# A change to a kernel

A Trainium2 kernel in raw Bass. Each change is traced through the code before it is run; then its result is given, and at the end why.

## The inputs

From the reference program:

~~~python
D_MODEL = 1024
BATCH = 1
SEQ = 512
DEPTH = 1
D_MIX = D_MODEL
D_REC = D_MIX // 2
D_ATT = D_MIX - D_REC
N_LRU_BLOCKS = 8
LRU_BLOCK = D_REC // N_LRU_BLOCKS
LRU_C = 8.0
CONV_WIDTH = 4
HEAD_DIM = 64
N_HEADS = D_ATT // HEAD_DIM
DILATED_PATTERNS = ((128, 1), (512, 4), (2048, 16))
ROPE_THETA = 10000.0
NORM_EPS = 1e-6
NEG_INF = -1e30
D_IN_PROJ = 2 * D_REC + 4 * D_ATT
SPLIT_IDX = (D_REC, 2 * D_REC, 2 * D_REC + D_ATT, 2 * D_REC + 2 * D_ATT, 2 * D_REC + 3 * D_ATT)
GRID_W = 64
CTX_LEN = 256
N_BRANCH = 3
BRANCH_WIDTH = D_MODEL // 2
POOL_WINDOWS = (2, 4, 8, 16)
POOL_GROUPS = len(POOL_WINDOWS)
POOL_GROUP_DIM = BRANCH_WIDTH // POOL_GROUPS
DIFF_HEAD_DIM = 64
DIFF_HEADS = BRANCH_WIDTH // (2 * DIFF_HEAD_DIM)
DIFF_V_DIM = 2 * DIFF_HEAD_DIM
DIFF_QK_WIDTH = DIFF_HEADS * 2 * DIFF_HEAD_DIM
DIFF_V_WIDTH = DIFF_HEADS * DIFF_V_DIM
ROPE_AXIS_FREQS = DIFF_HEAD_DIM // 4
Q_BLOCK = 128
RWKV_HEAD = 64
RWKV_HEADS = BRANCH_WIDTH // RWKV_HEAD
DECAY_LORA = 64
def setup_inputs(seed=0):
    out = dict(first_inputs(seed))
    for name, value in second_inputs(seed + 1).items():
        if name != "x":
            out[name + "_2"] = value
    return out
def setup_inputs(seed=0):
    import zlib
    import numpy as np
    out = dict(_drawn_inputs(seed))
    spreads = {}
    factors = {'conv_b': 3.531,
     'b_rg_a': 8.0,
     'b_rg_x': 8.0,
     'norm1_g_2': 4.24,
     'norm2_g_2': 3.234,
     'pool_scale_2': 3.405,
     'q_norm_g_2': 8.0,
     'k_norm_g_2': 8.0,
     'lambda_qk_2': 4.548,
     'subln_g_2': 27.596,
     'decay_w2_2': 6.55,
     'aaa_a0_2': 2.711,
     'aaa_a2_2': 3.628,
     'k_k_2': 22.417,
     'k_a_2': 3.399,
     'gn_w_2': 43.028,
     'gn_b_2': 64.0}
    for name, (base, spread) in spreads.items():
        noise = np.random.default_rng([zlib.crc32(name.encode()), seed]).standard_normal(out[name].shape)
        drawn = base * np.exp(spread * noise) if base else spread * noise
        out[name] = jnp.asarray(drawn.astype(out[name].dtype))
    for name, factor in factors.items():
        out[name] = (out[name] * factor).astype(out[name].dtype)
    return out
~~~

## The kernel

This version passes the check below. Parts that the changes do not touch are left out, as marked.

~~~python
import math
from contextlib import ExitStack
import numpy as np
import concourse.bass as bass
from concourse import mybir
F = mybir.dt.float32
I32 = mybir.dt.int32
U32 = mybir.dt.uint32
ALU = mybir.AluOpType
ACT = mybir.ActivationFunctionType
AX = mybir.AxisListType.X
D = 1024
S = 512
CTX = 256
NP = 16
NO = 8
NB = NP + NO
ROUND = 12582912.0
KAPPA = math.exp(-0.5)
EPS = 1e-6
# ... lines 21 to 27 stand in the diff
    ("k_a", 4), ("r_k", 4), ("pscale", 4), ("b_mod", 16), ("npre", 8),
]
COLS = {}
_o = 0
# ... lines 32 to 35 left out
CONST_SPEC = [
    ("ident", 128), ("ones", 128), ("blk64", 128), ("perm1", 128), ("perm2", 128), ("tri", 128),
    ("selp", 36), ("invf", 1), ("sgn", 1), ("iota32", 32), ("grp32", 32), ("iota128", 128), ("ind", 32), ("pick", 3),
]
MASK_SPEC = [("lm0", 6 * 64), ("lm1", 6 * 64), ("si0", 128), ("si1", 128), ("rs0", 512), ("rs1", 512), ("id64", 64), ("rest", 448)]
ROPE_SPEC = [("cos2", 512), ("sin2", 512), ("cnt", 2048)]
# ... lines 42 to 47 left out
CONSTS, NCONST = offsets(CONST_SPEC)
# ... lines 49 to 60 left out
    def up(self, *name):
        self.n += 16
        self.at[name] = self.n
        return self.sem, 16
    def __getitem__(self, name):
        return self.sem, self.at.get(name if isinstance(name, tuple) else (name,), 0)
class Line:
# ... lines 68 to 72 left out
    def wait_ge(self, *tokens):
        for sem, value in tokens:
            if value > self.seen.get(id(sem), 0):
                self.seen[id(sem)] = value
                self.e.wait_ge(sem, value)
    def then_inc(self, *name):
        if not self.chain:
            self.ins.then_inc(self.sem, 1)
            self.n += 1
        assert self.dry or self.at[name] == self.n, name
        assert not self.dry or name not in self.at, name
        self.at[name] = self.n
        return self
    def mark(self, *name):
        self.at[name] = self.n
    def last(self):
        return self.sem, self.n
# ... lines 90 to 101 left out
    def dma(self, out, in_, signal):
        self.e.dma_start(out, in_).then_inc(*signal)
    def gather(self, out, src, idx, signal):
        self.e.indirect_dma_start(out, None, src, bass.IndirectOffsetOnAxis(ap=idx, axis=0)).then_inc(*signal)
    def scatter(self, dst, idx, src, signal):
        self.e.indirect_dma_start(dst, bass.IndirectOffsetOnAxis(ap=idx, axis=0), src, None).then_inc(*signal)
    def tt(self, out, a, b, op):
        self.begins()
        return self.ends(self.e.tensor_tensor(out, a, b, op))
    def ts(self, out, a, s1, s2, op0, op1=None):
        self.begins()
        if s2 is None:
            return self.ends(self.e.tensor_scalar(out, a, s1, None, op0))
        return self.ends(self.e.tensor_scalar(out, a, s1, s2, op0, op1))
    def stt(self, out, a, s, b, op0, op1):
        self.begins()
        return self.ends(self.e.scalar_tensor_tensor(out=out, in0=a, scalar=s, in1=b, op0=op0, op1=op1))
    def cp(self, out, a):
        self.begins()
        return self.ends(self.e.tensor_copy(out, a))
# ... lines 122 to 127 left out
    def red(self, out, a, op, negate=None):
        self.begins()
        return self.ends(self.e.tensor_reduce(out, a, AX, op, negate=negate))
    def pred(self, out, mask, a):
        self.begins()
        return self.ends(self.e.copy_predicated(out, mask, a))
# ... lines 134 to 136 left out
    def scan(self, out, d0, d1):
        self.begins()
        return self.ends(self.e.tensor_tensor_scan(out, d0, d1, 0.0, ALU.mult, ALU.add))
# ... lines 140 to 148 left out
    def mm(self, out, lhs, rhs, start, stop):
        return self.ends(self.e.matmul(out, lhs, rhs, start=start, stop=stop))
# ... lines 151 to 154 left out
        self.tile, self.place, self.freed = tile, {}, {}
# ... lines 156 to 158 left out
    def take(self, ring, *name):
        i = self.turn.get(ring, 0)
        self.turn[ring] = i + 1
        banks = ring[i % len(ring)]
        banks = banks if isinstance(banks, tuple) else (banks,)
        tokens = [t for b in banks if self.who[b] is not None for t in self.freed.get(self.who[b], ())]
        for b in banks:
            self.who[b] = name
        if len(banks) == 1:
            self.place[name] = self.tile[:, banks[0], :]
        else:
            self.place[name] = self.tile[:, banks[0]:banks[-1] + 1, :].rearrange("p a b -> p (a b)")
        return tokens
    def __getitem__(self, name):
        return self.place[name if isinstance(name, tuple) else (name,)]
    def free(self, token, *name):
        self.freed[name] = (token,)
# ... lines 176 to 190 left out
    def get(self, w, dt=None, **dims):
        a = self.t[:, self.top:self.top + w]
        self.top += w
        assert self.top <= self.n, (self.top, self.n)
        if dt is not None:
            a = a.bitcast(dt)
        if dims:
            names = " ".join(dims)
            a = a.rearrange(f"p ({names}) -> p {names}", **dims)
        return a
def bc(ap, n):
    return ap.unsqueeze(2).broadcast_to([128, ap.shape[1], n])
def bm(ap, n):
    return ap.unsqueeze(1).broadcast_to([128, n, ap.shape[1]])
ALL8 = (0, 1, 2, 3, 4, 5, 6, 7)
# ... lines 206 to 215 left out
class Stream:
    def __init__(self, bufs, counts, order):
        self.bufs, self.counts = bufs, counts
        self.slot = {c: n % len(bufs) for n, c in enumerate(order)}
        self.before = {c: order[n - len(bufs)] for n, c in enumerate(order) if n >= len(bufs)}
# ... lines 221 to 224 left out
    def landed(self, c):
        return self.count(c)["w", c]
MAIN_CHUNKS = [0, 1, 2, 3, 6, 7, 8, 9, 10, 11, 4, 5, *range(14, 24), 12, 13, 24, 25, *range(26, 34), *range(40, 45)]
# ... lines 228 to 238 left out
def build(nc, T_):
# ... lines 240 to 242 left out
    mods2 = internal("mods2", (2, 6144))
# ... lines 244 to 253 left out
    fdv = fd.rearrange("(t p) d -> p t d", p=128)
    ctx = ExitStack()
    with ctx:
# ... lines 257 to 260 left out
        T, V, A, G, Y = Line(sem("s_pe"), False), Line(sem("s_dve"), True), Line(sem("s_act"), True), \
            Line(sem("s_pool"), True), Line(sem("s_sp"), False)
        ps = Psum(PSUM)
        counts = []
        def dma(name):
            counts.append(Count(sem("d_" + name)))
            return counts[-1]
# ... lines 268 to 272 left out
        d_xb, d_re0, d_re1, d_rt, d_fd, d_rc = [
            dma(n) for n in ("xb", "re0", "re1", "rt", "fd", "rc")]
        d_xg, d_yo = [dma("xg0"), dma("xg1")], [dma("yo0"), dma("yo1")]
# ... lines 276 to 280 left out
        ar = Arena(A_, NCOL)
        wbufs = [ar.get(4096) for _ in range(3)]
        W = Stream(wbufs, [dma(f"w{i}") for i in range(3)], MAIN_CHUNKS)
        cst, par, eps = ar.get(NCONST), ar.get(NPARAM), ar.get(4)
        cs, lamc, iov, iovn = ar.get(256, k=8, v=32), ar.get(1), ar.get(16, I32), ar.get(1, I32)
        C = {n: cst[:, a:b] for n, (a, b) in CONSTS.items()}
        P = {n: par[:, a:b] for n, (a, b) in COLS.items()}
        ident, ones = C["ident"], C["ones"]
        mark0 = ar.top
        X, HT = ar.get(4096, t=4, d=1024), ar.get(4096, k=8, s=512)
# ... lines 291 to 317 left out
        ar.top = base + 2048
# ... lines 319 to 335 left out
        ar.top = mark2
# ... lines 337 to 347 left out
        ar.top = mark4
        GW, GBi, B2 = W2.rearrange("p (m s) -> p m s", m=4), A2.rearrange("p (m s) -> p m s", m=4), R
        def place(first, w, **dims):
            for r in (*first, ar):
                if r.top + w <= r.n:
                    return r.get(w, **dims)
            raise AssertionError("no room")
# ... lines 355 to 357 left out
        class Rec:
# ... lines 359 to 383 left out
            def part(self, t, n, c):
                return (R[:, :, 128 * (c - 2):128 * (c - 1)], K[:, :, c4(c)], KK[:, :, c4(c)])[t] if n == 0 else self.own[t]
        c4 = lambda n: slice(128 * n, 128 * n + 128)
        recs = [Rec(d) for d in range(2)]
        GO, GP3 = ar.get(512), [ar.get(512, k=4, n=128) for _ in range(3)]
        b01_top = mark2 + 10240 + SMALL + 8192
        assert b01_top >= mark4
        ar.top = b01_top
        B01, MG = ar.get(4096, b=2, m=4, s=512), ar.get(4096, m=8, s=512)
        gt = [HT[:, i, :] for i in range(8)]
        early = W.buf(42)[:, 0:2048].rearrange("p (m s) -> p m s", m=4)
        br = [early, B01[:, 1], B2]
        ar.top = mark2 + 10240
# ... lines 397 to 405 stand in the diff
        OVi, OVx, cnt, ov, o1, onesr = [ar.get(32) for _ in range(6)]
        EID, EB = ar.get(16), ar.get(32)
        SUM = ar.get(160, t=5, e=32)
        DI, TOK, IDX = ar.get(8, I32, t=4, e=2), ar.get(4, I32), ar.get(NB, I32)
        keep = ar.top
        assert keep == mark2 + 10240 + SMALL, keep - mark2 - 10240
        rowA, gs2, sh2, n2 = [ar.get(1024) for _ in range(4)]
        sq3 = n2
        WRT = ar.get(288, k=8, e=36)
        assert ar.top <= mk_top
        ar.top = mark2 + 2048
        ht3 = [ar.get(1024) for _ in range(4)]
        tt_ = [ar.get(512) for _ in range(2)]
        ar.top = mark2 + 8192
        YO = [ar.get(1024) for _ in range(2)]
        ar.top = keep
# ... lines 422 to 424 left out
        rest += [ar.get(4096), HT.rearrange("p k s -> p (k s)")]
        ar.top = mark2
# ... lines 427 to 430 left out
        rowC = ar.get(1024)
# ... lines 432 to 436 left out
        WE = Stream(ebufs, [dma(f"we{i}") for i in range(8)], used(NP))
# ... lines 438 to 441 left out
        wk = lambda c: W.buf(c).rearrange("p (k n) -> p k n", k=8)
        wq = lambda c: W.buf(c).rearrange("p (k n) -> p k n", k=4)
        q4 = lambda b: b.rearrange("p (q s) -> p q s", q=4)
        def load(c):
            if c in W.before:
                Y.wait_ge(T["w", W.before[c]])
# ... lines 448 to 452 left out
        def modulation_row(j):
            T.wait_ge(V["cs"], W.landed(j), *ps.take(ALL8, "mr", j))
# ... lines 455 to 457 left out
        def modulation_columns(j):
            T.wait_ge(A["mr", j], d_cst["cst"], *ps.take(ALL8, "mc", j))
# ... lines 460 to 463 left out
        def turn8(name, n, h, ring):
            for half in range(2):
                T.wait_ge(*ps.take(ring, name, n, half))
                b = ps[name, n, half]
                for q in range(4):
                    T.tr(b[:, c4(q)], h[:, c4(4 * half + q)], ident)
                T.then_inc(name, n, half)
        def turn8_act(name, n, dst, i):
            A.wait_ge(T[name, n, 0])
            A.act(dst[:, 0:4, c4(i)], q4(ps[name, n, 0]), ACT.Copy).then_inc(name, n, 0)
            ps.free(A.last(), name, n, 0)
        def turn8_dve(name, n, dst, i):
            V.wait_ge(T[name, n, 1])
            V.cp(dst[:, 4:8, c4(i)], q4(ps[name, n, 1])).then_inc(name, n, 1)
            ps.free(V.last(), name, n, 1)
# ... lines 479 to 525 left out
        def pre_vector():
# ... lines 527 to 541 left out
            for i in range(4):
                V.ts(ht1[i], X[:, i, :], small1[:, 24 + i:25 + i], None, ALU.mult).then_inc("n1", i)
# ... lines 544 to 547 left out
            for j in (2, 3):
                columns(j)
                o = mods[:, 4 * j:4 * j + 4]
                V.stt(o, o, 1.0, P["npre"][:, 4 * j - 8:4 * j - 4], ALU.add, ALU.mult).then_inc("gmod", j)
# ... lines 552 to 561 left out
        def proj1_tensor():
            def rotate(c, m):
                yield
                T.wait_ge(V["raw1", c, m], *ps.take(ALL8, "rot1", c, m))
                T.mm(ps["rot1", c, m], C["perm1"], tm[m % 2], True, True).then_inc("rot1", c, m)
            late = Late()
            T.wait_ge(A["ht"], V["ht"])
            for c, m in PROJ1:
                T.wait_ge(W.landed(c), *ps.take(ALL8, "p1", c, m))
# ... lines 571 to 600 left out
        def proj1_vector():
            def rotate(c, m):
# ... lines 603 to 605 left out
                V.cp(raw, b).then_inc("raw1", c, m)
# ... lines 607 to 646 left out
        def ada_tensor(j, q, ring):
            c, M = ada_chunk(j), ada_m(j)
            if q < 2:
                if q == 0:
                    T.wait_ge(W.landed(c), *ps.take(ring, "ada", j))
# ... lines 652 to 687 left out
        def lru_tensor(x):
            m = (x - 2) // 7
            if x % 7 == 2 and m < 4:
                for j in range(2):
                    T.wait_ge(V["xc", m], d_wbd["wbd"], *ps.take(ABANK, "gate", m, j))
                    T.mm(ps["gate", m, j], wbd[:, c4(4 * j + m)], XC[:, m, :], True, True).then_inc("gate", m, j)
            if x in (30, 31):
                if x == 30:
                    T.wait_ge(*ps.take(ABANK, "rs"))
                for m in (2 * x - 60, 2 * x - 59):
                    T.wait_ge(A["rsq", m])
                    T.mm(ps["rs"], ones, tm[m % 2], m == 0, m == 3).then_inc("rs", m)
# ... lines 700 to 742 left out
        def lru_vector(x):
# ... lines 744 to 758 left out
            if x % 7 == 5 and 0 <= m < 4:
                V.stt(tm[3], tm[3], 2.0, tm[4], ALU.mult, ALU.mult).then_inc("ms", m)
# ... lines 761 to 775 left out
        def att_tensor():
            def scores(x):
# ... lines 778 to 780 left out
                T.mm(ps["s1", x][:, 0:n], QT[hb:hb + 64, m, c4(i)], KT[hb:hb + 64, m, 0:n], True, True).then_inc("s1", x)
# ... lines 782 to 784 left out
            for x in range(len(IT1) + 3):
# ... lines 786 to 798 left out
                if 0 <= x - 3 < len(IT1):
                    i, h = IT1[x - 3]
                    if h == 0:
                        T.wait_ge(*ps.take(OBANK, "o1", i))
# ... lines 803 to 843 left out
        def att_vector():
            def gated(i):
                V.wait_ge(T["yt", i])
                V.cp(YBT[:, :, c4(i)], q4(ps["yt", i])).then_inc("ybt", i)
                ps.free(V.last(), "yt", i)
            V.wait_ge(d_lnc["lnc"], d_na["na"])
            for x in range(len(IT1) + 3):
                if x < len(IT1):
# ... lines 852 to 858 left out
                    V.red(st1[:, 56 + x % 3:57 + x % 3], s[:, 0:n], ALU.max, negate=True).then_inc("m1", x)
# ... lines 860 to 862 left out
                if 0 <= x - 3 < len(IT1) and IT1[x - 3][1] == 7:
# ... lines 864 to 876 left out
                    V.stt(y, y, st1[:, 48 + i:49 + i], nbb, ALU.mult, ALU.mult).then_inc("yb", i)
# ... lines 878 to 899 left out
        def out1_tensor():
            T.wait_ge(V["yan"])
            for i in range(4):
                for hf in range(2):
                    T.wait_ge(W.landed(12 + hf), V["ybt", i], *ps.take(ALL8, "mix", i, hf))
# ... lines 905 to 946 left out
        def out1_vector():
# ... lines 948 to 957 left out
            for i in range(4):
# ... lines 959 to 962 left out
                V.cp(mx[:, 512:1024], ps["mix", i, 1]).then_inc("mix", i)
# ... lines 964 to 967 left out
                V.tt(X[:, i, :], X[:, i, :], mx, ALU.add).then_inc("x1", i)
# ... lines 969 to 998 left out
        def proj2_tensor():
            def pooled(m):
                yield
                T.wait_ge(V["pool", m], d_tb["sub"], *ps.take(ALL8, "pw", m))
                T.mm(ps["pw", m], PW[:, m, :], pt[(m + 1) % 2][:, 0:512], True, True).then_inc("pw", m)
            def normed(n, m):
                yield
                w = wide(n)
                T.wait_ge(A["sq", n, m], *ps.take(ALL8, "bs", n, m))
                T.mm(ps["bs", n, m][:, 0:w], C["blk64"], sq_of[n](m), True, True).then_inc("bs", n, m)
                if n != "kc":
                    yield
                    T.wait_ge(V["nrm", n, m], *ps.take(ALL8, "rot2", n, m))
                    T.mm(ps["rot2", n, m], C["perm2"], raw_of[n](m), True, True).then_inc("rot2", n, m)
            late = Late()
            T.wait_ge(*ht_ready())
            for n, m in TILES2:
                c = CHUNK2[n]
                T.wait_ge(W.landed(c), *ps.take(ALL8, "p2", n, m))
# ... lines 1018 to 1029 left out
        def proj2_scalar():
            def normed(n, m):
# ... lines 1032 to 1040 left out
                A.act(sq_of[n](m), ps["bs", n, m][:, 0:w], ACT.Sqrt, bias=eps[:, 0:1], scale=1.0 / 64).then_inc("rt", n, m)
# ... lines 1042 to 1123 left out
            def out(i):
                T.wait_ge(V["yd", i], *ps.take(XBANK, "tb", i))
                for q in range(4):
                    T.tr(ps["tb", i][:, c4(q)], ATN[i % 2][:, c4(q)], ident)
                T.then_inc("tb", i)
# ... lines 1129 to 1187 left out
            def out(i):
                V.wait_ge(T["tb", i])
                V.cp(B1[:, :, c4(i)], q4(ps["tb", i])).then_inc("b1", i)
                ps.free(V.last(), "tb", i)
# ... lines 1192 to 1241 left out
        def proj3_tensor():
            def values(fi):
                for hf in range(2):
                    T.wait_ge(V["sh", fi], *ps.take(ALL8, "vt", fi, hf))
# ... lines 1246 to 1250 left out
            def keys(m):
                for hf, (o, n) in enumerate(((0, 512), (512, 256))):
                    T.wait_ge(A["kq", m], *ps.take(ALL8, "kb", m, hf))
                    T.mm(ps["kb", m, hf][:, 0:n], C["blk64"], kt[m % 2][:, o:o + n], True, True).then_inc("kb", m, hf)
# ... lines 1255 to 1257 left out
            for c, m, fi in TILES3:
                T.wait_ge(W.landed(c))
                w = wk(c)
                if has_c(fi):
                    T.wait_ge(*ps.take(ALL8, "p3c", fi))
# ... lines 1263 to 1265 left out
                T.wait_ge(*ps.take(ALL8, "p3", fi))
# ... lines 1267 to 1369 left out
        def rec_order():
            def slot(n):
# ... lines 1372 to 1437 left out
        def finish_tensor(c, ring, wait):
# ... lines 1439 to 1442 left out
            T.mm(ps["fg", c], SG[:, c4(i)], G2, True, True).then_inc("fg", c)
# ... lines 1444 to 1450 left out
        def finish_scalar(c, st, wait):
# ... lines 1452 to 1457 left out
            A.act(B2[:, :, c4(c - 2)], q4(ps["ft", c]), ACT.Copy).then_inc("b2", c)
            ps.free(A.last(), "ft", c)
            yield
        def finish_vector(d, n, c, q_, st, y_done):
# ... lines 1462 to 1471 left out
            V.red(st[:, 8:16], q3, ALU.add).then_inc("fv", c)
# ... lines 1473 to 1688 left out
        def rec_vector(step, d, n, h_, fin):
# ... lines 1690 to 1692 left out
            flat = lambda a: a.rearrange("p m s -> p (m s)")
            if step == "p2":
# ... lines 1695 to 1698 left out
                V.scan(L[:, back], MM["rs%d" % d][:, back], sig[:, back]).then_inc("ls", d, n)
# ... lines 1700 to 1774 left out
            elif step == "m":
# ... lines 1776 to 1779 left out
                if i < 12:
                    V.tt(B.MP[i % 4], m4(ps["x0", d, n, h_][:, 256:512]), B.MP[(i - 1) % 4], ALU.add)
                    ps.free(V.last(), "x0", d, n, h_)
                    V.tt(B.MP[i % 4], B.MP[i % 4], bc(B.DD[n % 3][:, :, B.halves[h_]], 64), ALU.mult).then_inc("mp", d, i)
# ... lines 1784 to 1796 left out
        def merge_sync():
# ... lines 1798 to 1804 left out
            for j in range(8, 24):
                Y.wait_ge(V["mg", *GJ[j - 8]])
# ... lines 1807 to 1814 left out
        def merge_gpsimd():
            G.wait_ge(T["lu", 0, 5, 5], V["tu", 0, 5])
            G.dma(early.rearrange("p m s -> p (m s)"), brd[0], d_re0.up("b0"))
            for c in (40, 41):
                if c == 41:
                    G.wait_ge(*rend(0), *rend(1))
                G.wait_ge(T["w", W.before[c]])
# ... lines 1822 to 1830 left out
        def merge_tensor(last):
            for n, m in GJ:
                cb = 40 + n
                T.wait_ge(d_b4[n]["w"] if n < 2 else W.landed(cb), *ps.take(BRBANK, "br", n, m))
# ... lines 1835 to 1845 left out
        def merge_scalar(last):
            A.wait_ge(*rend(0), *rend(1))
            for j, (n, m) in enumerate(GJ):
# ... lines 1849 to 1852 left out
                if (n, m) == (1, 7):
                    A.mark("br0")
        def merge_vector(last):
            V.wait_ge(*rend(0), *rend(1))
            for j, (n, m) in enumerate(GJ):
                if (n, m) == (2, 0):
                    V.mark("br0")
                    V.wait_ge(T["br0"], A["br0"])
                    V.zero(onesr, value=1.0)
                    V.zero(GP, value=-3.0e38)
                    V.zero(SUM[:, 0, :])
                    V.zero(LE, value=-3.0e38)
                    V.wait_ge(d_rt["tok"])
                    V.cp(TOKF, TOK)
                    V.stt(gs2, gs2, 1.0, n2, ALU.add, ALU.mult)
                gg = gt[j % 8]
                V.wait_ge(A["sgt", n, m], T["br", n, m])
                if n == 0:
                    V.tt(MG[:, m, :], gg, ps["br", n, m], ALU.mult)
                    ps.free(V.last(), "br", n, m)
                else:
                    V.tt(gg, gg, ps["br", n, m], ALU.mult)
                    ps.free(V.last(), "br", n, m)
                    V.tt(MG[:, m, :], MG[:, m, :], gg, ALU.add)
# ... lines 1877 to 2014 stand in the diff
            V.tt(dif.unsqueeze(2), TV[:, :, 1:2], TV[:, :, 0:1], ALU.subtract).then_inc("dif")
            V.wait_ge(A["exd"])
            V.ts(g1_, exd, 1.0, None, ALU.add)
            V.rec(g1_, g1_)
            V.tt(g1_, g1_, pg, ALU.mult)
            V.tt(g2_, g1_, exd, ALU.mult)
# ... lines 2021 to 2035 stand in the diff
            for n, (p, q) in enumerate(used(NP)):
                Y.wait_ge(free[n] if n < 8 else T["we", WE.before[p, q]])
                chunk = 45 + 3 * (p + NP * (q % 2)) + q // 2
                Y.dma(WE.buf((p, q)), T_["w"][chunk], WE.count((p, q)).up("w", (p, q)))
        def expert_turn_tensor(T, ps, p, xg):
            T.wait_ge(xg)
            for half_ in range(2):
                T.wait_ge(*ps.take(ALL8, "tn", p, half_))
                for q in range(4):
                    T.tr(ps["tn", p, half_][:, c4(q)], XG[p % 2][:, c4(4 * half_ + q)], ident)
                T.then_inc("tn", p, half_)
        def expert_enter_tensor(T, V, ps, p, j, W_):
            w = [W_.buf((p, 2 * j + s)).rearrange("p (k n) -> p k n", k=8) for s in range(2)]
            T.wait_ge(W_.landed((p, 2 * j)), W_.landed((p, 2 * j + 1)), V["xt", p, 1], *ps.take(ALL8, "en", p, j))
# ... lines 2050 to 2054 left out
            for q in (2 * j, 2 * j + 1):
                T.mark("we", (p, q))
        def expert_back_tensor(T, V, ps, p):
            T.wait_ge(V["ac", p], *ps.take(ALL8, "eb", p))
            for q in range(4):
                T.tr(ps["eb", p][:, c4(q)], AC[p % 2][:, c4(q)], ident)
            T.then_inc("eb", p)
        def expert_leave_tensor(T, A, ps, p, W_):
            w = [W_.buf((p, 4 + s)).rearrange("p (k n) -> p k n", k=4) for s in range(2)]
            T.wait_ge(W_.landed((p, 4)), W_.landed((p, 5)), A["act", p])
            for hf in range(2):
                T.wait_ge(*ps.take(ALL8, "dn", p, hf))
                for k in range(4):
                    for s in range(2):
                        r = slice(64 * s, 64 * s + 64)
                        T.mm(ps["dn", p, hf][r, :], ACT_T[p % 2][:, k, r], w[s][:, k, hf * 512:(hf + 1) * 512], k == 0, k == 3)
# ... lines 2071 to 2077 stand in the diff
                    expert_enter_tensor(T, V, ps, p, 0, W_)
                if p >= 1:
                    expert_back_tensor(T, V, ps, p - 1)
                if p < n:
# ... lines 2082 to 2090 stand in the diff
                    if p > 1:
                        V.wait_ge(T["en", p - 2, 1])
                    V.cp(XT[p % 2][:, 4 * half_:4 * half_ + 4, :], q4(ps["tn", p, half_])).then_inc("xt", p, half_)
                    ps.free(V.last(), "tn", p, half_)
            turn(0)
            for p in range(n + 1):
                if p < n:
                    V.wait_ge(A["sg", p])
                    V.tt(SGm[p % 2], SGm[p % 2], ps["en", p, 0], ALU.mult)
                    ps.free(V.last(), "en", p, 0)
                    V.wait_ge(T["en", p, 1])
                    if p > 1:
                        V.wait_ge(T["eb", p - 2])
                    V.tt(AC[p % 2], SGm[p % 2], ps["en", p, 1], ALU.mult).then_inc("ac", p)
# ... lines 2105 to 2110 stand in the diff
                    A.wait_ge(T["en", p, 0])
                    if p > 1:
                        A.wait_ge(V["ac", p - 2])
                    A.act(SGm[p % 2], ps["en", p, 0], ACT.Sigmoid).then_inc("sg", p)
# ... lines 2115 to 2128 left out
        end6 = lambda: (T["end6"], V["end6"], A["end6"], G["end6"], d_yo[0]["yo", NP - 2], d_yo[1]["yo", NP - 1])
# ... lines 2130 to 2146 left out
        def over_gpsimd(e):
# ... lines 2148 to 2152 left out
            G.wait_ge(oT["end"], oV["end"], oA["end"], d_yoo[0]["yo", NO - 2], d_yoo[1]["yo", NO - 1])
# ... lines 2154 to 2161 left out
        def over_scalar(e):
# ... lines 2163 to 2165 left out
            oA.wait_ge(d_yoo[0]["yo", NO - 2], d_yoo[1]["yo", NO - 1])
        tV, tA, tG = Line(sem("t_dve"), True), Line(sem("t_act"), True), Line(sem("t_pool"), True)
        def tail_gpsimd():
# ... lines 2169 to 2172 left out
            for i in (0, 2):
                tG.wait_ge(tV["y", i])
                tG.tt(X[:, i, :], X[:, i, :], y12[i][0], ALU.add).then_inc("x3", i)
        def tail_scalar():
            for i in range(4):
                tA.wait_ge(d_y12[i][1], V["gate"])
                tA.act(y12[i][0], y12[i][0], ACT.Identity, scale=Gg[:, i, 0:1]).then_inc("y", i)
        def tail_vector():
            tV.wait_ge(d_rc["rowC"])
            for i in range(4):
# ... lines 2183 to 2185 left out
                tV.tt(b0, b0, rowC, ALU.mult).then_inc("y", i)
                if i % 2:
                    tV.tt(X[:, i, :], X[:, i, :], b0, ALU.add).then_inc("x3", i)
# ... lines 2189 to 2193 left out
        def fork(e, over, *lines):
            for n in lines:
                n.begin(e, False)
            lines[0].wait_ge(V["iov"])
            r = e.value_load(iovn[0:1, 0:1], min_val=0, max_val=2 * NO)
            with e.If(r > 0):
                over(e)
        def tensor_program(e):
# ... lines 2202 to 2212 left out
            for i, step in enumerate(ORDER):
                rec_tensor(*step, fin)
                for _ in range(GATE_STEPS[i]):
# ... lines 2216 to 2222 stand in the diff
                over_tensor(None)
            else:
                fork(e, over_tensor, oT)
        def vector_program(e):
# ... lines 2227 to 2235 left out
            fin = {}
            V.wait_ge(*end4())
            for step in ORDER:
# ... lines 2239 to 2245 stand in the diff
                over_vector(None)
            else:
                fork(e, over_vector, oV)
            tV.begin(e, e is None)
            tail_vector()
        def scalar_program(e):
# ... lines 2252 to 2261 left out
            for i, step in enumerate(ORDER):
# ... lines 2263 to 2267 left out
            experts_scalar(T, V, A, ps, NP, 0, d_yo)
            A.mark("end6")
# ... lines 2270 to 2276 left out
        def gpsimd_program(e):
# ... lines 2278 to 2280 left out
            out1_gpsimd()
            proj2_gpsimd()
            diff_gpsimd()
# ... lines 2284 to 2289 stand in the diff
                over_gpsimd(None)
            else:
                seen = dict(G.seen)
                G.wait_ge(V["iov"])
                r = e.value_load(iovn[0:1, 0:1], min_val=0, max_val=2 * NO)
# ... lines 2295 to 2299 left out
        def sync_program(e):
# ... lines 2301 to 2312 left out
            else:
                seen = dict(Y.seen)
                Y.wait_ge(V["iov"])
# ... lines 2316 to 2419 left out
        before = (t < s) if d == 0 else (t > s)
# ... lines 2421 to 2423 left out
def rope_constants():
# ... lines 2425 to 2431 left out
    cnt = []
# ... lines 2433 to 2473 left out
~~~

## The check

Each version is built for the chip and then run in the instruction-level simulator with its race detector on. The run must end, and the outputs must be finite and agree with the reference within bounds. A version can fail by a data race, a semaphore race, a deadlock, NaN or inf, wrong values, a read of memory that it has not written, or a refusal by the build. The simulator fills memory that was never written with NaN and refuses most reads of bytes that still belong to an earlier tile. The race detector takes semaphore waits and drains, with what follows from them, as order. Queue order serves between TensorE's matmuls and transposes, except in the row-tile case below; on another engine it does not order a compute instruction's write after an earlier compute instruction's read, whatever the distance. It also counts as data races, when nothing orders them, two engines on one PSUM bank and 32-partition quadrant, reads included; two matmuls from different row tiles of one tiling mode into one bank and quadrant; and two Pool instructions in which different Q7 cores both read or both write the same 16 partitions, the cores being counted from each operand's start partition. A wait on an engine's compute instruction covers its earlier compute instructions. Most reads of SBUF or PSUM bytes last written under another tensor's name are refused, padding included.

## Change 1, to the kernel above

~~~diff
--- before.py
+++ after.py
@@ -21,7 +21,7 @@
 GN_EPS = 64e-5
 NCOL = 53100
 WOVEN = 14
-SMALL = 1972
+SMALL = 1868
 COL_SPEC = [
     ("c", 8), ("c2", 8), ("cc", 8), ("conv_w", 16), ("conv_b", 4), ("b_a", 4), ("b_x", 4), ("lam", 4),
     ("norm_rec", 4), ("qn", 1), ("kn", 1), ("mu0", 15), ("mu1", 15), ("w0", 8), ("a0", 8), ("k_k", 4),
@@ -397,9 +397,10 @@
         GP, GM = [ar.get(32, t=4, e=8) for _ in range(2)]
         GI, TIx = [ar.get(32, U32, t=4, e=8) for _ in range(2)]
         TV = ar.get(32, t=4, e=8)
-        RT = ar.get(4 * 36, t=4, e=36)
-        EQ, LE, E1, E2, IN, RK, Q_, QP, DM = [ar.get(128, t=4, e=32) for _ in range(9)]
-        EF, DF, Gg, PT = [ar.get(8, t=4, e=2) for _ in range(4)]
+        EQ, LE, IN, RK, Q_, QP, DM = [ar.get(128, t=4, e=32) for _ in range(7)]
+        E12 = ar.get(256, t=4, j=2, e=32)
+        E1, E2 = E12[:, :, 0, :], E12[:, :, 1, :]
+        EF, DF, Gg, PT, R12, P12, Q12, H64, COL = [ar.get(8, t=4, e=2) for _ in range(9)]
         TOKF = ar.get(4)
         grp, sm_, pg, dif, exd, g1_, g2_ = [ar.get(4) for _ in range(7)]
         gex = ar.get(16, t=4, e=4)
@@ -1877,138 +1878,145 @@
                 V.then_inc("mg", n, m)
                 for g in last:
                     next(g, None)
-        at_row = lambda i, j: tt_[j][:, c4(i)]
-        in_pair = lambda i, j: (Q_, QP)[j].rearrange("p t e -> p (t e)")[:, NB * i:NB * i + NB]
+        at_row = lambda i, j: rowC[:, 512 * j + 128 * i:512 * j + 128 * i + 128]
+        in_pair = lambda i, j: (Q_, QP)[j].rearrange("p t e -> p (t e)")[:, NP * i:NP * i + NP]
+        in_over = lambda i, j: (Q_, QP)[j].rearrange("p t e -> p (t e)")[:, NO * i:NO * i + NO]
+        SIX, RANK, SLOT = (0, 1, 2, 3, 4, 5), (6,), (7,)
         def route_tensor():
-            T.wait_ge(V["mg", 2, 7])
+            def out(i, hf):
+                T.wait_ge(W.landed(43 + hf), *ps.take(SIX, "ow", i, hf))
+                for k in range(8):
+                    T.mm(ps["ow", i, hf], MG[:, k, c4(i)], wk(43 + hf)[:, k, :], k == 0, k == 7)
+                T.then_inc("ow", i, hf)
+                if i == 3:
+                    T.mark("w", 43 + hf)
+            def logits(i):
+                T.wait_ge(A["f4", i, 0], V["f4", i, 1], d_rt["wr"], *ps.take(SIX, "rt", i))
+                for k in range(8):
+                    T.mm(ps["rt", i][:, 0:36], HT[:, k, c4(i)], WRT[:, k, :], k == 0, k == 7)
+                T.then_inc("rt", i)
+            def rank(i):
+                T.wait_ge(V["in", i], *ps.take(RANK, "rank", i))
+                T.mm(ps["rank", i][:, 0:32], C["tri"], IN[:, i, :], True, False)
+                T.mm(ps["rank", i][:, 0:32], ones, SUM[:, i, :], False, True).then_inc("rank", i)
+            def slots(i):
+                for j in range(2):
+                    T.wait_ge(V["slot", i, j])
+                    T.mm(ps["slots"][:, 0:NP], at_row(i, j), in_pair(i, j), (i, j) == (0, 0), (i, j) == (3, 1))
+            T.wait_ge(V["mg", 2, 7], *ps.take(SLOT, "slots"))
             for i in range(5):
                 if i < 4:
-                    for hf in range(2):
-                        T.wait_ge(W.landed(43 + hf), *ps.take(ALL8, "ow", i, hf))
-                        for k in range(8):
-                            T.mm(ps["ow", i, hf], MG[:, k, c4(i)], wk(43 + hf)[:, k, :], k == 0, k == 7)
-                        T.then_inc("ow", i, hf)
-                        if i == 3:
-                            T.mark("w", 43 + hf)
+                    out(i, 0)
+                if i > 1:
+                    rank(i - 2)
                 if i:
                     T.wait_ge(V["h3", i - 1])
-                    turn8("f4", i - 1, ht3[i - 1], ALL8)
-                    T.wait_ge(A["f4", i - 1, 0], V["f4", i - 1, 1], d_rt["wr"], *ps.take(ALL8, "rt", i - 1))
-                    for k in range(8):
-                        T.mm(ps["rt", i - 1][:, 0:36], HT[:, k, c4(i - 1)], WRT[:, k, :], k == 0, k == 7)
-                    T.then_inc("rt", i - 1)
-            T.wait_ge(V["in"], *ps.take(ALL8, "rank"))
-            b, flat = ps["rank"], lambda a: a.rearrange("p t e -> p (t e)")
-            T.mm(b[:, 0:128], C["tri"], flat(IN), True, False)
-            T.mm(b[:, 0:128], ones, flat(SUM[:, 0:4, :]), False, True)
-            T.mm(b[:, 128:160], ones, SUM[:, 4, :], True, True).then_inc("rank")
-            T.wait_ge(*ps.take(ALL8, "slots"))
-            for i in range(4):
-                for j in range(2):
-                    T.wait_ge(V["slot", i, j])
-                    T.mm(ps["slots"][:, 0:NB], at_row(i, j), in_pair(i, j), (i, j) == (0, 0), (i, j) == (3, 1))
+                    turn8("f4", i - 1, ht3[i - 1], SIX)
+                if i < 4:
+                    out(i, 1)
+                if i > 1:
+                    slots(i - 2)
+                if i:
+                    logits(i - 1)
+            rank(3)
+            slots(3)
             T.then_inc("slots")
+            T.wait_ge(*ps.take(RANK, "cnt"))
+            T.mm(ps["cnt"][:, 0:32], ones, SUM[:, 4, :], True, True).then_inc("cnt")
             T.mark("end5")
+        def over_slots_tensor(p):
+            if p == 12:
+                T.wait_ge(*ps.take(ALL8, "slots2"))
+                for i in range(4):
+                    for j in range(2):
+                        T.wait_ge(V["slot2", i, j])
+                        T.mm(ps["slots2"][:, 0:NO], at_row(i, j), in_over(i, j), (i, j) == (0, 0), (i, j) == (3, 1))
+                T.then_inc("slots2")
         def route_scalar():
             ss = small
             for i in range(5):
+                if i:
+                    turn8_act("f4", i - 1, HT, i - 1)
                 if i < 4:
                     A.wait_ge(V["x2", i])
                     A.act(sq3, X[:, i, :], ACT.Square, accum_out=ss[:, i:i + 1])
                     A.act(ss[:, 8 + i:9 + i], ss[:, i:i + 1], ACT.Sqrt, bias=eps[:, 0:1], scale=1.0 / D).then_inc("ss", i)
-                    A.wait_ge(V["h3", i])
-                    A.dma(fdv[:, i, :], ht3[i], d_fd.up(i))
-                if i:
-                    turn8_act("f4", i - 1, HT, i - 1)
             A.wait_ge(V["gex"])
             A.act(gex, gex, ACT.Exp).then_inc("gex")
             A.wait_ge(V["dif"])
             A.act(exd, dif, ACT.Exp).then_inc("exd")
             A.mark("end5")
+        def route_gpsimd():
+            for i in range(4):
+                G.wait_ge(V["h3", i])
+                G.dma(fdv[:, i, :], ht3[i], d_fd.up(i))
         def route_vector():
             ss = small
-            def route(i):
-                turn8_dve("f4", i, HT, i)
+            def out(i, hf):
+                xs = X[:, i, hf * 512:(hf + 1) * 512]
+                V.wait_ge(T["ow", i, hf])
+                V.tt(tt_[hf], ps["ow", i, hf], rowA[:, hf * 512:(hf + 1) * 512], ALU.mult)
+                ps.free(V.last(), "ow", i, hf)
+                V.wait_ge(d_xb["x"])
+                V.tt(xs, xs, tt_[hf], ALU.add)
+            def group(i):
                 V.wait_ge(T["rt", i])
-                V.cp(RT[:, i, :], ps["rt", i][:, 0:36])
-                ps.free(V.last(), "rt", i)
-                V.cp(GP[:, i, 0:4], RT[:, i, 0:4])
+                V.cp(GP[:, i, 0:4], ps["rt", i][:, 0:4])
                 V.max8(GM[:, i, :], GP[:, i, :])
                 V.index8(GI[:, i, :], GM[:, i, :], GP[:, i, :])
                 V.cp(grp[:, i:i + 1], GI[:, i, 0:1])
                 V.ts(EQ[:, i, :], C["grp32"], grp[:, i:i + 1], None, ALU.is_equal)
-                V.pred(LE[:, i, :], EQ[:, i, :].bitcast(U32), RT[:, i, 4:36])
+                V.pred(LE[:, i, :], EQ[:, i, :].bitcast(U32), ps["rt", i][:, 4:36])
+                ps.free(V.last(), "rt", i)
+            def expert(i):
                 V.max8(TV[:, i, :], LE[:, i, :])
                 V.index8(TIx[:, i, :], TV[:, i, :], LE[:, i, :])
                 V.cp(EF[:, i, :], TIx[:, i, 0:2])
                 V.ts(E1[:, i, :], C["iota32"], EF[:, i, 0:1], None, ALU.is_equal)
                 V.ts(E2[:, i, :], C["iota32"], EF[:, i, 1:2], None, ALU.is_equal)
                 V.tt(IN[:, i, :], E1[:, i, :], E2[:, i, :], ALU.add)
-                V.tt(SUM[:, i + 1, :], SUM[:, i, :], IN[:, i, :], ALU.add)
+                V.tt(SUM[:, i + 1, :], SUM[:, i, :], IN[:, i, :], ALU.add).then_inc("in", i)
+                V.ts(H64[:, i, :], EF[:, i, :], NP - 0.5, 64.0, ALU.is_ge, ALU.mult)
+                V.stt(COL[:, i, :], H64[:, i, :], -NP / 64.0, EF[:, i, :], ALU.mult, ALU.add)
+                for j in range(2):
+                    V.ts(in_pair(i, j), C["iota32"][:, 0:NP], COL[:, i, j:j + 1], TOKF[:, i:i + 1], ALU.is_equal, ALU.mult)
+            def place(i):
+                V.wait_ge(T["rank", i])
+                b, prod = ps["rank", i][:, 0:32], DM.rearrange("p (a j) e -> p a j e", a=2)[:, i % 2]
+                V.tt(prod, E12[:, i], bm(b, 2), ALU.mult)
+                V.red(R12[:, i, :].unsqueeze(2), prod, ALU.add)
+                V.ts(Q12[:, i, :], R12[:, i, :], 63.5, 1000.0, ALU.is_ge, ALU.mult)
+                V.tt(Q12[:, i, :], Q12[:, i, :], H64[:, i, :], ALU.add)
+                V.tt(P12[:, i, :], Q12[:, i, :], R12[:, i, :], ALU.add)
+                for j in range(2):
+                    V.ts(at_row(i, j), C["iota128"], P12[:, i, j:j + 1], None, ALU.is_equal).then_inc("slot", i, j)
+                V.cp(RK[:, i, :], b)
+                ps.free(V.last(), "rank", i)
             for i in range(5):
                 if i < 4:
-                    for hf in range(2):
-                        xs = X[:, i, hf * 512:(hf + 1) * 512]
-                        V.wait_ge(T["ow", i, hf])
-                        V.tt(tt_[hf], ps["ow", i, hf], rowA[:, hf * 512:(hf + 1) * 512], ALU.mult)
-                        ps.free(V.last(), "ow", i, hf)
-                        V.wait_ge(d_xb["x"])
-                        V.tt(xs, xs, tt_[hf], ALU.add)
+                    out(i, 0)
+                if i > 1:
+                    place(i - 2)
+                if i:
+                    turn8_dve("f4", i - 1, HT, i - 1)
+                if i < 4:
+                    out(i, 1)
                     V.then_inc("x2", i)
+                if i:
+                    group(i - 1)
+                if i < 4:
                     V.wait_ge(A["ss", i])
                     V.rec(ss[:, 16 + i:17 + i], ss[:, 8 + i:9 + i])
                     V.stt(ht3[i], X[:, i, :], ss[:, 16 + i:17 + i], gs2, ALU.mult, ALU.mult)
                     V.tt(ht3[i], ht3[i], sh2, ALU.add).then_inc("h3", i)
                 if i:
-                    route(i - 1)
-            V.then_inc("in")
-            V.wait_ge(T["rank"])
-            V.cp(RK, ps["rank"][:, 0:128].rearrange("p (t e) -> p t e", t=4))
-            V.cp(cnt, ps["rank"][:, 128:160])
-            ps.free(V.last(), "rank")
-            V.ts(ov, cnt, -32.5, 1.0 / 64, ALU.add, ALU.mult)
-            V.ts(ov, ov, ROUND, None, ALU.add)
-            V.ts(ov, ov, -ROUND, 0.0, ALU.add, ALU.max)
-            V.scan(OVi, onesr, ov)
-            V.tt(OVx, OVi, ov, ALU.subtract)
-            V.ts(QP, RK, 63.5, None, ALU.is_ge)
-            V.ts(Q_, RK, -31.5, 1.0 / 64, ALU.add, ALU.mult)
-            V.ts(Q_, Q_, ROUND, None, ALU.add)
-            V.ts(Q_, Q_, -ROUND, None, ALU.add)
-            V.stt(RK, Q_, -64.0, RK, ALU.mult, ALU.add)
-            V.ts(EB, C["iota32"], NP - 0.5, 64.0 * NB - NP, ALU.is_ge, ALU.mult)
-            V.tt(EB, EB, C["iota32"], ALU.add)
-            V.tt(DM, Q_, bm(OVx, 4), ALU.add)
-            V.ts(IN, DM, NO + 0.5, 64.0 * NB - NO, ALU.is_ge, ALU.mult)
-            V.tt(DM, DM, IN, ALU.add)
-            V.stt(DM, DM, NP - 1.0, bm(EB, 4), ALU.add, ALU.subtract)
-            V.tt(DM, DM, QP, ALU.mult)
-            V.tt(DM, DM, bm(EB, 4), ALU.add)
-            V.stt(DM, RK, float(NB), DM, ALU.mult, ALU.add)
-            for j, E_ in enumerate((E1, E2)):
-                V.tt(E_, E_, DM, ALU.mult)
-                V.red(DF[:, :, j:j + 1], E_, ALU.add)
-            V.cp(DI, DF)
-            V.ts(PT, DF, 0.5 - 0.5 * NB, 1.0 / NB, ALU.add, ALU.mult)
-            V.ts(PT, PT, ROUND, None, ALU.add)
-            V.ts(PT, PT, -ROUND, None, ALU.add)
-            V.stt(DF, PT, -float(NB), DF, ALU.mult, ALU.add)
-            for i in range(4):
-                for j in range(2):
-                    V.ts(at_row(i, j), C["iota128"], PT[:, i, j:j + 1], None, ALU.is_equal)
-                    V.ts(in_pair(i, j), C["iota32"][:, 0:NB], DF[:, i, j:j + 1], TOKF[:, i:i + 1], ALU.is_equal, ALU.mult)
-                    V.then_inc("slot", i, j)
+                    expert(i - 1)
+            place(3)
             V.wait_ge(T["slots"])
-            V.cp(IDX, ps["slots"][:, 0:NB]).then_inc("idx")
+            V.cp(IDX[:, 0:NP], ps["slots"][:, 0:NP]).then_inc("idx")
             ps.free(V.last(), "slots")
-            V.cp(iovn, OVi[:, 31:32])
-            for j in range(2 * NO):
-                V.ts(o1, OVi, j + 0.5, None, ALU.is_le)
-                V.red(EID[:, j:j + 1], o1, ALU.add)
-            V.ts(EID, EID, 31.0, None, ALU.min)
-            V.cp(iov, EID).then_inc("iov")
             V.ts(pg.unsqueeze(2), GM[:, :, 0:1], -1.0, None, ALU.mult)
-            V.tt(gex, RT[:, :, 0:4], bc(pg, 4), ALU.add).then_inc("gex")
+            V.tt(gex, GP[:, :, 0:4], bc(pg, 4), ALU.add).then_inc("gex")
             V.wait_ge(A["gex"])
             V.red(sm_, gex, ALU.add)
             V.rec(pg, sm_)
@@ -2021,15 +2029,70 @@
             V.cp(Gg[:, :, 0], g1_)
             V.cp(Gg[:, :, 1], g2_).then_inc("gate")
             V.mark("end5")
+        def over_slots_vector():
+            V.wait_ge(T["cnt"])
+            V.cp(cnt, ps["cnt"][:, 0:32])
+            ps.free(V.last(), "cnt")
+            V.ts(ov, cnt, -32.5, 1.0 / 64, ALU.add, ALU.mult)
+            V.ts(ov, ov, ROUND, None, ALU.add)
+            V.ts(ov, ov, -ROUND, 0.0, ALU.add, ALU.max)
+            V.scan(OVi, onesr, ov)
+            V.tt(OVx, OVi, ov, ALU.subtract)
+            yield
+            V.cp(iovn, OVi[:, 31:32])
+            for j in range(2 * NO):
+                V.ts(o1, OVi, j + 0.5, None, ALU.is_le)
+                V.red(EID[:, j:j + 1], o1, ALU.add)
+                if j % 4 == 3:
+                    yield
+            V.ts(EID, EID, 31.0, None, ALU.min)
+            V.cp(iov, EID).then_inc("iov")
+            V.ts(QP, RK, 63.5, None, ALU.is_ge)
+            V.ts(Q_, RK, -31.5, 1.0 / 64, ALU.add, ALU.mult)
+            V.ts(Q_, Q_, ROUND, None, ALU.add)
+            V.ts(Q_, Q_, -ROUND, None, ALU.add)
+            V.stt(RK, Q_, -64.0, RK, ALU.mult, ALU.add)
+            yield
+            V.ts(EB, C["iota32"], NP - 0.5, 64.0 * NB - NP, ALU.is_ge, ALU.mult)
+            V.tt(EB, EB, C["iota32"], ALU.add)
+            V.tt(DM, Q_, bm(OVx, 4), ALU.add)
+            V.ts(IN, DM, NO + 0.5, 64.0 * NB - NO, ALU.is_ge, ALU.mult)
+            V.tt(DM, DM, IN, ALU.add)
+            V.stt(DM, DM, NP - 1.0, bm(EB, 4), ALU.add, ALU.subtract)
+            V.tt(DM, DM, QP, ALU.mult)
+            yield
+            V.tt(DM, DM, bm(EB, 4), ALU.add)
+            V.stt(DM, RK, float(NB), DM, ALU.mult, ALU.add)
+            for j, E_ in enumerate((E1, E2)):
+                V.tt(E_, E_, DM, ALU.mult)
+                V.red(DF[:, :, j:j + 1], E_, ALU.add)
+            V.cp(DI, DF)
+            yield
+            V.ts(PT, DF, 0.5 - 0.5 * NB, 1.0 / NB, ALU.add, ALU.mult)
+            V.ts(PT, PT, ROUND, None, ALU.add)
+            V.ts(PT, PT, -ROUND, None, ALU.add)
+            V.stt(DF, PT, -float(NB), DF, ALU.mult, ALU.add)
+            for i in range(4):
+                for j in range(2):
+                    V.ts(at_row(i, j), C["iota128"], PT[:, i, j:j + 1], None, ALU.is_equal)
+                    V.ts(in_over(i, j), C["iota32"][:, NP:NB], DF[:, i, j:j + 1], TOKF[:, i:i + 1], ALU.is_equal, ALU.mult)
+                    V.then_inc("slot2", i, j)
+                if i % 2:
+                    yield
+            yield
+            V.wait_ge(T["slots2"])
+            V.cp(IDX[:, NP:NB], ps["slots2"][:, 0:NO])
+            V.mark("idx2")
+            ps.free(V.last(), "slots2")
         end5 = lambda: (T["end5"], V["end5"], A["end5"], d_fd[3], d_y0["y0"])
         def experts_gpsimd():
             G.wait_ge(V["idx"], d_fd[3])
             for p in range(NP):
                 if p > 1:
                     G.wait_ge(T["tn", p - 2, 1])
-                if p == 2:
-                    G.dma(rowC, mods2[0, 5120:6144].partition_broadcast(128), d_rc.up("rowC"))
                 G.gather(XG[p % 2], fd, IDX[:, p:p + 1], d_xg[p % 2].up("xg", p))
+            G.wait_ge(T["slots2"])
+            G.dma(rowC, mods2[0, 5120:6144].partition_broadcast(128), d_rc.up("rowC"))
         def experts_sync():
             free = [T["w", MAIN_CHUNKS[-3]], T["w", 41], T["w", MAIN_CHUNKS[-2]], T["w", MAIN_CHUNKS[-1]],
                     T["rt", 3], T["rt", 3], T["ow", 3, 1], T["rt", 3]]
@@ -2071,7 +2134,7 @@
                 T.then_inc("dn", p, hf)
             for q in (4, 5):
                 T.mark("we", (p, q))
-        def experts_tensor(T, V, A, ps, W_, xg, n):
+        def experts_tensor(T, V, A, ps, W_, xg, n, over_slots=lambda p: None):
             expert_turn_tensor(T, ps, 0, xg[0]["xg", 0])
             for p in range(n + 1):
                 if p < n:
@@ -2082,9 +2145,10 @@
                     expert_enter_tensor(T, V, ps, p, 1, W_)
                 if p + 1 < n:
                     expert_turn_tensor(T, ps, p + 1, xg[(p + 1) % 2]["xg", p + 1])
+                over_slots(p)
                 if p >= 1:
                     expert_leave_tensor(T, A, ps, p - 1, W_)
-        def experts_vector(T, V, A, ps, n):
+        def experts_vector(T, V, A, ps, n, over_slots=iter(())):
             def turn(p):
                 for half_ in range(2):
                     V.wait_ge(T["tn", p, half_])
@@ -2105,6 +2169,8 @@
                     ps.free(V.last(), "en", p, 1)
                 if p + 1 < n:
                     turn(p + 1)
+                if p:
+                    next(over_slots, None)
         def experts_scalar(T, V, A, ps, n, first, yo):
             for p in range(n + 1):
                 if p < n:
@@ -2216,7 +2282,7 @@
                     next(gates)
             merge_tensor([fin[0, 5], fin[1, 5]])
             route_tensor()
-            experts_tensor(T, V, A, ps, WE, d_xg, NP)
+            experts_tensor(T, V, A, ps, WE, d_xg, NP, over_slots_tensor)
             T.mark("end6")
             if e is None:
                 oT.begin(None, True)
@@ -2239,7 +2305,7 @@
                 rec_vector(*step, fin)
             merge_vector([fin[0, 5], fin[1, 5]])
             route_vector()
-            experts_vector(T, V, A, ps, NP)
+            experts_vector(T, V, A, ps, NP, over_slots_vector())
             V.mark("end6")
             if e is None:
                 oV.begin(None, True)
@@ -2284,6 +2350,7 @@
             proj3_gpsimd()
             rec_gpsimd()
             merge_gpsimd()
+            route_gpsimd()
             experts_gpsimd()
             G.mark("end6")
             if e is None:
~~~

### Trace

1. Hunks in order.
 - `SMALL` goes from 1972 to 1868.
 - The arena drops `RT`, packs `E1`/`E2` into `E12`, and adds `R12, P12, Q12, H64, COL`.
 - `at_row` moves into `rowC`. `in_pair` narrows to NP columns and `in_over` is new. The bank rings `SIX`, `RANK`, `SLOT` (banks 0-5, 6, 7) are new.
 - `route_tensor` interleaves out, rank, turn, slots and logits, and ends with a take of `"cnt"` on bank 6.
 - `over_slots_tensor` is new, acting at p == 12.
 - The fd stores move from the scalar queue to `route_gpsimd`.
 - `route_vector` is split into `out/group/expert/place`. The overflow work moves to the generator `over_slots_vector`.
 - The `rowC` load moves after the gathers, behind `T["slots2"]`.
 - `experts_tensor` and `experts_vector` get hooks, and the callers pass them.

2. Space. `RT` gives back 144. `E12` at 256 equals the old `E1` + `E2`. Small tiles go from 4 × 8 = 32 to 9 × 8 = 72. Net -144 + 40 = -104, and 1972 - 104 = 1868. The assert on `keep` holds by this sum.

3. Index shapes. `at_row(3, 1)` ends at 512 + 384 + 128 = 1024, the width of `rowC`. `in_pair(3, j)` ends at 64 of 128, and `in_over(3, j)` at 32. `DM.rearrange(... a=2)[:, i % 2]` is [128, 2, 32], which matches `E12[:, i]` and `bm(b, 2)`. The rank matmuls write 32 columns and `place` reads 32. No operand is illegal here; the VectorE reads take one PSUM input each.

4. Does rewriting `at_row` for the overflow race with the first slot matmuls? The vector queue has `V.wait_ge(T["slots"])` before `idx`, so those reads are complete before the generator's writes. The `rowC` load waits on `T["slots2"]`, which covers the second set. The placement of `rowC` itself is in left-out lines.

5. Route pipeline by hand. At i = 0 TensorE runs out(0,0) and out(0,1). VectorE evacuates both, marks `x2`, and writes `h3` 0. At i = 1 it runs out(1,0), turn of tile 0, out(1,1), logits(0); VectorE follows with out, the f4 copy, out, group(0), h3 1, expert(0). At i = 2 rank(0) waits on `V["in", 0]`, set at the end of VectorE's i = 1, which needs only logits(0). slots(0) waits on `slot 0, j`, written by place(0) after rank(0). At i = 4 the same holds with tile 3's logits, then rank(3) and slots(3). SIX gets five takes per middle trip, and the owner six takes back has been evacuated already. No cycle in this part.

6. End of route on TensorE: `T.wait_ge(*ps.take(RANK, "cnt"))` waits for the free of rank 3, made by `place(3)` after `V.cp(RK[:, 3, :], b)`. The matmul runs and signals. Bank 6 is now owned by `("cnt",)`. Who frees it? Only `ps.free(V.last(), "cnt")` in `over_slots_vector`, after `V.cp(cnt, ps["cnt"][:, 0:32])`.

7. When does that copy run? `over_slots_vector` contains `yield`, so nothing of it is issued until the first `next`. The call in `experts_vector` is `if p: next(over_slots, None)`, placed after `turn(p + 1)`. The first is therefore at the end of p = 1. Before it VectorE's queue holds: turn(0); p = 0 with waits on `A["sg", 0]` and `T["en", 0, 1]`, then turn(1); p = 1 with waits on `A["sg", 1]`, `T["en", 1, 1]`, then turn(2), which waits on `T["tn", 2, 0]` and `T["tn", 2, 1]`.

8. When does TensorE next need bank 6? The expert functions all take from `ALL8`, which rotates over banks 0 to 7. Takes in issue order: (1) tn 0 0, (2) tn 0 1, (3) en 0 0, (4) en 0 1, (5) tn 1 0, (6) tn 1 1, (7) en 1 0, (8) eb 0. `over_slots(0)` does nothing, and `expert_leave_tensor` only starts at p = 1, after these. Eight successive takes of an eight-entry ring cover every bank whatever `turn` held, so one of them gets bank 6. All eight precede `en 1 1`, because at p = 1 the order is enter 0, back, enter 1.

9. Does that take really wait? `take` returns the tokens of `self.freed.get(self.who[b], ())`, and `who[6]` is `("cnt",)`. The free is recorded under that same name. The token is the VectorE count at the `cnt` copy, higher than anything TensorE has waited for, so `wait_ge` issues it. Could the record be absent when tensor code is emitted? Programs are written to run with `e is None` first, and `then_inc` asserts counts against `self.at`, a dry pass filling the tables; every cross-engine free rests on it.

10. The cycle: TensorE, at one of takes 1 to 8, waits for VectorE's `cnt` copy. VectorE's queue reaches that copy only after `T["en", 1, 1]` and `T["tn", 2, 1]`, which TensorE issues after the blocked take. The Trainium skill's PSUM page says the VectorE queue is strict FIFO, so the copy cannot overtake its waits. Even with bank 6 as the eighth take, `eb 0`, `en 1 1` lies behind it. The old code freed its rank bank inside `route_vector`, before any expert take.

11. Remaining places. Twelve `next` calls bring the generator to its `slots2` wait at p = 12, with `slot2` 3 1 written at p = 10. TensorE issues `slots2` at p = 12 before leave 11, so that handshake has no cycle of its own. GpSimd waits for `slots2` only after all 16 gathers. The fd stores wait on `V["h3", i]` and gathers wait on `d_fd[3]`.

12. Weighing. The bank 6 hold is certain on every schedule and stops the machine in the first two expert pairs, before outputs are written. No earlier race appears in the printed lines. The forecast is a deadlock between the tensor and vector queues.

Verdict before the run: it deadlocks (chance of passing: 4 in 100).

### Result

The version deadlocked.

~~~text
DeadlockException: Deadlock detected!
simulate(): machine quiescent with 13 timeline(s) still parked — deadlock:
  Core 0: PE waits for DVE, DVE waits for PE.
  The program has branches, so an instruction said to be still to come may never run.
  Core 0: PE is stuck at I-6577 (Matmult, kernel.py:152): s_dve (Sem101) is 1247 and must be >= 1251. DVE I-11270 (TensorTensor, kernel.py:110) would add 1, but comes 1 instruction after I-11269, where DVE is stuck; 137 more instructions would add to it.
  Core 0: DVE is stuck at I-11269 (EventSemaphore, just before kernel.py:110): s_pe (Sem100) is 812 and must be >= 814. PE I-6580 (Matmult, kernel.py:152) would add 1, but comes 3 instructions after I-6577, where PE is stuck; 105 more instructions would add to it.
  Core 0: SP is stuck at I-14710 (DMACopy, kernel.py:103): s_pe (Sem100) is 812 and must be >= 814. PE I-6580 (Matmult, kernel.py:152) would add 1, but comes 3 instructions after I-6577, where PE is stuck; 105 more instructions would add to it.
  Core 0: ACT is stuck at I-13699 (EventSemaphore, just before kernel.py:148): s_pe (Sem100) is 812 and must be >= 813. PE I-6580 (Matmult, kernel.py:152) would add 1, but comes 3 instructions after I-6577, where
~~~

## Trying a fix

Step 10 holds. PE I-6577 opens `eb 0`; its last transpose I-6580 would bring s_pe to 813. DVE waits for 814, `en 1 1`. The wanted s_dve 1251 is the `cnt` copy, after `ac 1` and two `xt 2`. The copy must be queued before any expert wait.

~~~diff
--- before.py
+++ after.py
@@ -2029,9 +2029,9 @@
             V.cp(Gg[:, :, 0], g1_)
             V.cp(Gg[:, :, 1], g2_).then_inc("gate")
-            V.mark("end5")
-        def over_slots_vector():
             V.wait_ge(T["cnt"])
             V.cp(cnt, ps["cnt"][:, 0:32])
             ps.free(V.last(), "cnt")
+            V.mark("end5")
+        def over_slots_vector():
             V.ts(ov, cnt, -32.5, 1.0 / 64, ALU.add, ALU.mult)
             V.ts(ov, ov, ROUND, None, ALU.add)
~~~

The `cnt` matmul needs only the free of rank 3, already queued in `place(3)`, so VectorE can wait for it in `route_vector` and release bank 6 before the expert takes. The overflow steps keep their yields, and `slots2` is written and read at p = 12 with its bank freed before the ring returns. The remaining risk is a race or stale wait in left-out overflow or tail lines that the deadlock hid. Chance of passing: 80 in 100.

The patched version passed the check.

The run confirms that with the bank 6 copy in `route_vector` the check passes, the `slots2` handshake and the `rowC` load included; the patched version was not run on a chip. The patch cures the fault. Only the `cnt` wait and copy lose their place among the expert steps. "The copy must be queued before any expert wait" is too strong: after `turn(1)` at p = 0, still ahead of the wait on `T["en", 1, 1]`, would serve too, since the blocked take is the eighth (not run).

## Why change 1 failed

The rule that decides the case is in the code: `take` makes TensorE wait for the free recorded by a bank's previous owner. With it goes the strict FIFO order of the VectorE queue, from the Trainium skill's PSUM page. Before the change the rank bank was freed inside `route_vector`, ahead of every expert wait. The emitted semaphore waits of the failing version are circular, so a chip would hang too (not run).

The trace in hindsight. Steps 6 to 10 decided it and hold. Step 5 says too little where it lets `in` 0 need only `logits(0)`: VectorE's queue also has the wait on `A["ss", 1]` ahead of `expert(0)`. ScalarE reaches that signal with `f4` 0 and `x2` 1, both issued without `in` 0, so there is still no cycle. Step 10 left open which take blocks; the run settles it as the eighth, with the instruction names read from the counts, since the message prints none. Step 9's doubt whether the free is recorded is settled too, since PE does wait for it. Recounted and right: -104 for `SMALL`, the twelfth `next` at p = 12, `slot2` 3 1 at p = 10. Step 11's handshake was not reached by the failing run; the patched version ran through it and passed. Step 4 left the placement of `rowC` to left-out lines, and the patched version met no race there.

To carry over. When a PSUM bank's evacuating copy is moved into a deferred generator, list the takes the producer issues before the generator's first step. If the ring wraps onto that bank before an instruction the evacuating engine must first wait for, the queues deadlock.
